# A change to a kernel

A Trainium2 kernel in Tile for eight cores. Each change is traced through the code before it is run; then its result is given, and at the end why.

## The inputs

From the reference program:

~~~python
D_MODEL = 1024
BATCH = 1
SEQ = 1024
DEPTH = 1
HEAD_DIM = 64
D_MIX = D_MODEL
A_GROUPS = 4
A_WIDTH = A_GROUPS * HEAD_DIM
B_HEADS = 12
B_WIDTH = B_HEADS * HEAD_DIM
CHUNK = 128
DILATED_CONFIGS = ((128, 1), (512, 4), (2048, 16))
NUM_BUCKETS = 32
MAX_DISTANCE = 2048
D_FF = 2816
CONV_WIDTH = 3
IN_COLS = 2 * A_WIDTH + 3 * B_WIDTH
NORM_EPS = 1e-6
NEG_INF = -1e30
kernel_name = "hybrid_gmlp_dilated_attn_convffn"
_first_inputs = setup_float32
_narrow_inputs = setup_float32
~~~

The reference program's inputs, by name, type and shape, before any split over the cores:

~~~text
x: bfloat16 [1, 1024, 1024]
norm_mix_pre: bfloat16 [1, 1024]
norm_mix_post: bfloat16 [1, 1024]
norm_ffn_pre: bfloat16 [1, 1024]
norm_ffn_post: bfloat16 [1, 1024]
w_in: bfloat16 [1, 1024, 2816]
ln_v_gain: bfloat16 [1, 4, 64]
ln_v_bias: bfloat16 [1, 4, 64]
spatial_w: bfloat16 [1, 4, 128, 128]
spatial_b: bfloat16 [1, 4, 128]
rel_bias: bfloat16 [32, 12]
w_out: bfloat16 [1, 1024, 1024]
w_gate: bfloat16 [1, 1024, 2816]
w_up: bfloat16 [1, 1024, 2816]
conv_w: bfloat16 [1, 3, 2816]
conv_b: bfloat16 [1, 2816]
w_down: bfloat16 [1, 2816, 1024]
~~~

## The kernel

This version passes the check below.

~~~python
import math
import numpy as np
import ml_dtypes
from concourse import mybir
import concourse.bass as bass
from concourse.libnrt import PhysicalAddress, get_dma_mask_from_physical, logical_to_physical_core_id
BF = mybir.dt.bfloat16
F32 = mybir.dt.float32
ACT = mybir.ActivationFunctionType
ALU = mybir.AluOpType
AX = mybir.AxisListType
NEG = -1e30
EPS = 1e-6
DILS = (1, 4, 16)
def input_shard_spec():
    return {}
def _bucket(dist):
    d = np.maximum(dist, 1).astype(np.float32)
    large = 16 + (np.log(d / np.float32(16)) / np.float32(math.log(2048 / 16)) * np.float32(16))
    large = np.minimum(large.astype(np.int32), 31)
    return np.where(dist < 16, dist, large)
def _consts():
    bf = ml_dtypes.bfloat16
    eye = np.eye(128, dtype=np.float32)
    flip = eye[::-1].copy()
    perm2 = np.zeros((4, 128, 128), np.float32)
    for r in range(4):
        for i in range(128):
            perm2[r, i, 4 * (i % 32) + r] = 1
    perm3 = np.zeros((8, 128, 128), np.float32)
    for c in range(8):
        for j in range(128):
            perm3[c, j, 8 * (j % 16) + c] = 1
    triu = np.triu(np.ones((128, 128), np.float32))
    mats = np.concatenate([eye, flip, triu] + list(perm2) + list(perm3), axis=1).astype(bf)
    p = np.arange(128)
    mask2 = (p[:, None] // 32 == np.arange(4)[None]).astype(np.float32)
    mask3 = (p[:, None] // 16 == np.arange(8)[None]).astype(np.float32)
    mask3h = ((p[:, None] - 64) // 16 == np.arange(4)[None]).astype(np.float32)
    masks = np.concatenate([mask2, mask3, mask3h], axis=1).astype(bf)
    onehot = np.zeros((33, 3, 384), np.float32)
    j = np.arange(384)
    for c, dil in enumerate(DILS):
        rel = j - 127
        ok = (rel >= 0) & (rel <= 128)
        if c == 2:
            ok = ok & (rel % 2 == 0) & (rel < 128)
            rel = rel // 2
        b = _bucket(np.clip(rel, 0, 128) * dil)
        for jj in range(384):
            if ok[jj]:
                onehot[b[jj], c, jj] = 1
            else:
                onehot[32, c, jj] = NEG
    corev = np.zeros((8, 128, 4), np.float32)
    for r in range(8):
        s = r % 2
        corev[r, :, 0] = NEG * (1 - s)
        corev[r, :, 1] = np.where(p >= 64, NEG * (1 - s), 0.0)
        corev[r, :, 2] = 1.0 if r > 0 else 0.0
    return mats, masks, onehot.reshape(33, 1152).astype(bf), corev
def kernel(tc, ins, outs):
    nc = tc.nc
    mats_np, masks_np, onehot_np, corev_np = _consts()
    mats_d = nc.inline_tensor(mats_np, "c_mats")
    masks_d = nc.inline_tensor(masks_np, "c_masks")
    onehot_d = nc.inline_tensor(onehot_np, "c_onehot")
    corev_d = nc.inline_tensor(corev_np, "c_core")
    bias_d = nc.dram_tensor("bias_scratch", [2, 1152], BF)
    PE = mybir.EngineType.PE
    SP = mybir.EngineType.SP
    E = mybir.EngineType
    x = ins["x"][0]
    w_in = ins["w_in"][0].rearrange("(k p) c -> p k c", p=128)
    RG = [list(range(8))]
    with (
        tc.tile_pool(name="main", bufs=1) as mp,
        tc.tile_pool(name="rot", bufs=3) as rot,
        tc.tile_pool(name="ga", bufs=1) as ga,
        tc.tile_pool(name="psum", bufs=5, space=bass.MemoryType.PSUM) as pp,
        tc.tile_pool(name="psumo", bufs=1, space=bass.MemoryType.PSUM) as po,
        tc.manual_schedule(engines={PE, SP, E.Activation, E.DVE, E.Pool}),
    ):
        def ps(shape, dt=F32, name="ps"):
            return pp.tile(shape, dt, name=name, tag="ps")
        ident = mp.tile([128, 128], BF, name="ident")
        xts = [ga.tile([128, 1024], BF, name=f"xt{i}", offset=i * 2048) for i in range(8)]
        vecs = mp.tile([104, 128], BF, name="vecs")
        nc.sync.dma_start(out=xts[0][:], in_=x[0:128, :])
        nc.scalar.dma_start(out=ident[:], in_=mats_d[:, 0:128])
        nc.sync.dma_start(out=xts[1][:], in_=x[128:256, :])
        nc.scalar.dma_start(out=vecs[0:8, :], in_=ins["norm_mix_pre"][0].rearrange("(k p) -> k p", p=128))
        w_up = mp.tile([128, 8, 2816], BF, name="w_up")
        wo = mp.tile([128, 8, 1024], BF, name="wo", tag="wo")
        mats = mp.tile([128, 14, 128], BF, name="mats")
        masks = mp.tile([128, 16], BF, name="masks")
        corev = mp.tile([128, 4], F32, name="corev")
        rb = mp.tile([33, 2], BF, name="rb")
        wsp = mp.tile([128, 128], BF, name="wsp")
        bsb = mp.tile([128, 128], BF, name="bsb")
        lng = mp.tile([128, 2, 64], BF, name="lng")
        gpost = mp.tile([128, 3, 1024], BF, name="gpost")
        xown = mp.tile([128, 1024], BF, name="xown")
        hank = mp.tile([128, 2, 3, 256], BF, name="hank")
        vcol = mp.tile([128, 104], F32, name="vcol")
        mhalf = mp.tile([128, 8], F32, name="mhalf")
        recv2 = mp.tile([128, 8, 128], BF, name="recv2")
        recv1 = mp.tile([128, 4, 128], BF, name="recv1")
        hT = ga.tile([128, 8, 1024], BF, name="hT", offset=16384)
        wi = ga.tile([128, 8, 512], BF, name="wi", offset=32768)
        onehot = ga.tile([33, 1152], BF, name="onehot", offset=40960)
        ep = tc.tile_pool(name="early", bufs=1)
        early = ep.__enter__()
        QT = early.tile([128, 1024], BF, name="QT")
        KT = early.tile([128, 1024], BF, name="KT")
        QTp = early.tile([64, 1536], BF, name="QTp")
        KTp = early.tile([64, 1536], BF, name="KTp")
        VTp = early.tile([128, 1536], BF, name="VTp")
        QTw = early.tile([128, 1024], BF, name="QTw")
        KTw = early.tile([128, 1024], BF, name="KTw")
        VTw = early.tile([128, 1024], BF, name="VTw")
        ssq = early.tile([128, 8], F32, name="ssq")
        rstd = early.tile([128, 8], F32, name="rstd")
        bsv = early.tile([2, 1152], BF, name="bsv")
        Hm = early.tile([128, 2, 128], BF, name="Hm")
        H3m = early.tile([128, 128], BF, name="H3m")
        send2 = early.tile([128, 8, 128], BF, name="send2")
        guv = early.tile([128, 512], BF, name="guv")
        send1 = early.tile([64, 8, 128], BF, name="send1")
        ap_ = tc.tile_pool(name="att", bufs=1)
        att = ap_.__enter__()
        nc.vector.memset(mhalf[:], -0.5)
        nc.vector.memset(rb[:], 1.0)
        wz = mp.tile([128, 256], BF, name="wz")
        nc.vector.memset(wz[:], 0.0)
        for t in (QTp, KTp):
            nc.vector.memset(t[:, 0:512], 0.0)
        nc.vector.memset(VTp[64:128, 0:512], 0.0)
        for t in (QT, QTw):
            nc.vector.memset(t[64:65, :], 0.0)
        for t in (KT, KTw):
            nc.gpsimd.memset(t[64:65, :].bitcast(F32), float(np.array([0x3F803F80], np.uint32).view(np.float32)[0]))
        nc.scalar.preload_act_table(ACT.Gelu_apprx_tanh)
        pid = nc.partition_id()
        half = pid % 2
        pair = pid // 2
        nc.gpsimd.dma_start(out=onehot[:], in_=onehot_d[:, :])
        nc.gpsimd.dma_start(out=rb[0:32, 0:1], in_=ins["rel_bias"][:, bass.ds(pid, 1)])
        nc.gpsimd.dma_start(out=rb[0:32, 1:2], in_=ins["rel_bias"][:, bass.ds(pair + 8, 1)])
        nc.gpsimd.dma_start(out=corev[:], in_=corev_d[bass.ds(pid, 1), :, :].rearrange("a p c -> (a p) c"))
        for i in range(2, 4):
            nc.sync.dma_start(out=xts[i][:], in_=x[i * 128:(i + 1) * 128, :])
        cols = [512 + pid * 64, 512 + 512 + pair * 64,
                1280 + pid * 64, 1280 + 512 + pair * 64,
                2048 + pid * 64, 2048 + 512 + pair * 64,
                256 + pair * 64, pair * 64]
        for ci in range(0, 4):
            nc.sync.dma_start(out=wi[:, :, ci * 64:(ci + 1) * 64], in_=w_in[:, :, bass.ds(cols[ci], 64)])
        for i in range(4, 8):
            nc.sync.dma_start(out=xts[i][:], in_=x[i * 128:(i + 1) * 128, :])
        for ci in range(4, 8):
            nc.sync.dma_start(out=wi[:, :, ci * 64:(ci + 1) * 64], in_=w_in[:, :, bass.ds(cols[ci], 64)])
        paced = []
        def load(out, in_):
            d = nc.sync.dma_start(out=out, in_=in_)
            if len(paced) >= 2:
                tc.add_manual_dep(d.ins, paced[-2].ins.name,
                                  mybir.DependencyInfo(mybir.DependencyClass.Sync, mybir.DependencyReason.DATA),
                                  reason="pace")
            paced.append(d)
        flip = mats[:, 0, :]
        triu = mats[:, 1, :]
        perm2 = [mats[:, 2 + r, :] for r in range(4)]
        perm3 = [mats[:, 6 + c, :] for c in range(8)]
        mask2 = masks[:, 0:4]
        mask3 = masks[:, 4:12]
        mask3h = masks[:, 12:16]
        kneg = corev[:, 0:1]
        kneg3 = corev[:, 1:2]
        V = {}
        for cfg in ("1", "2", "3"):
            V[cfg] = att.tile([128, 8, 2, 128], BF, name=f"V{cfg}")
        z = {}
        for nm, nq in (("h", 4), ("f", 8)):
            z[nm] = att.tile([128, nq, 65], BF, name=f"z{nm}")
        vn = att.tile([128, 4, 128], BF, name="vn")
        def warm(n):
            p = ps([128, 512], F32, "warm")
            for _ in range(n):
                nc.tensor.matmul(p[:, 0:256], wz[:, 0:128], wz[:], start=True, stop=True, skip_group_check=True)
        warm(18)
        def rstd_of(out, src, n, scale):
            nc.vector.tensor_scalar(out, src, scale, EPS, op0=ALU.mult, op1=ALU.add)
            nc.gpsimd.tensor_tensor(out, out, mhalf[:, 0:n], op=ALU.pow)
        hs_ = {}
        def sq_stage(i):
            sq = rot.tile([128, 1024], BF, name="sq", tag="sq", bufs=2)
            nc.scalar.activation(sq[:], xts[i][:], ACT.Square, scale=1.0 / 32, accum_out=ssq[:, i:i + 1])
            rstd_of(rstd[:, i:i + 1], ssq[:, i:i + 1], 1, 1.0)
        def h_stage(i):
            h = rot.tile([128, 1024], BF, name="h", tag="h", bufs=3)
            nc.vector.tensor_scalar(h[:], xts[i][:], rstd[:, i:i + 1], None, op0=ALU.mult)
            hs_[i] = h
        def t_stage(i, act=False):
            pt = ps([128, 8, 128], BF, "pt")
            for k in range(8):
                nc.tensor.transpose(pt[:, k, :], hs_[i][:, k * 128:(k + 1) * 128], ident[:])
            dst = hT[:, :, i * 128:(i + 1) * 128]
            if act:
                nc.scalar.copy(out=dst, in_=pt[:])
            else:
                nc.vector.tensor_copy(out=dst, in_=pt[:])
        def inproj(th, g, ks=range(8)):
            ks = list(ks)
            p = ps([128, 512])
            for k in ks:
                nc.tensor.matmul(p[:], wi[:, k, g * 128:(g + 1) * 128], hT[:, k, th * 512:(th + 1) * 512], start=k == ks[0], stop=k == ks[-1])
            return p
        def evac(th, g, p):
            sl = slice(th * 512, (th + 1) * 512)
            slp = slice(512 + th * 512, 1024 + th * 512)
            if g == 0:
                nc.scalar.mul(QT[0:64, sl], p[0:64, :], 0.125)
                nc.vector.tensor_scalar(QTp[:, slp], p[64:128, :], 0.125, None, op0=ALU.mult)
            elif g == 1:
                nc.scalar.copy(out=KT[0:64, sl], in_=p[0:64, :])
                nc.vector.tensor_copy(out=KTp[:, slp], in_=p[64:128, :])
            else:
                nc.scalar.copy(out=VTw[0:64, sl], in_=p[0:64, :])
                nc.vector.tensor_copy(out=VTp[64:128, slp], in_=p[64:128, :])
        def fold(c0, c1, ks, eng):
            for k in ks:
                if eng == "act":
                    nc.scalar.mul(wi[:, k, c0:c1], wi[:, k, c0:c1], vcol[:, k:k + 1])
                else:
                    e = nc.vector if eng == "dve" else nc.gpsimd
                    e.tensor_scalar(wi[:, k, c0:c1], wi[:, k, c0:c1], vcol[:, k:k + 1], None, op0=ALU.mult)
        def bias_vectors():
            for c in range(3):
                pb = ps([2, 384], F32, f"pb{c}")
                nc.tensor.matmul(pb[:], rb[:], onehot[:, c * 384:(c + 1) * 384], start=True, stop=True)
                nc.scalar.copy(out=bsv[:, c * 384:(c + 1) * 384], in_=pb[:])
        for i in range(6):
            if i < 4:
                sq_stage(i)
            if 1 <= i <= 4:
                h_stage(i - 1)
            if i >= 2:
                t_stage(i - 2)
            if i == 2:
                pv = ps([128, 8], BF, "pv")
                nc.tensor.transpose(pv[0:128, 0:8], vecs[0:8, :], ident[0:8, 0:8])
                nc.vector.tensor_copy(out=vcol[:, 0:8], in_=pv[:, 0:8])
            if i == 3:
                fold(0, 256, range(4, 8), "act")
                bias_vectors()
        fold(0, 256, range(4), "dve")
        nc.sync.dma_start(out=bias_d[:, :], in_=bsv[:])
        nc.sync.dma_start(out=mats[:], in_=mats_d[:, 128:1920].rearrange("p (a b) -> p a b", b=128))
        nc.sync.dma_start(out=masks[:], in_=masks_d[:, :])
        for h in range(2):
            nc.sync.dma_start(out=hank[:, h, :, :], in_=bass.AP(bias_d, h * 1152, [[1, 128], [384, 3], [1, 256]]))
        nc.sync.dma_start(out=vecs[8:16, :], in_=ins["norm_ffn_pre"][0].rearrange("(k p) -> k p", p=128))
        nc.sync.dma_start(out=vecs[16:38, :], in_=ins["conv_b"][0].rearrange("(k p) -> k p", p=128))
        nc.sync.dma_start(out=vecs[38:104, :], in_=ins["conv_w"][0].rearrange("t (k p) -> (t k) p", p=128))
        nc.sync.dma_start(out=wsp[:], in_=ins["spatial_w"][0][bass.ds(pair, 1), :, :].rearrange("a t s -> (a t) s"))
        nc.sync.dma_start(out=bsb[64:128, :], in_=ins["spatial_b"][0][bass.ds(pair, 1), :].to_broadcast([64, 128]))
        nc.sync.dma_start(out=lng[:, 0, :], in_=ins["ln_v_gain"][0][bass.ds(pair, 1), :].to_broadcast([128, 64]))
        nc.sync.dma_start(out=lng[:, 1, :], in_=ins["ln_v_bias"][0][bass.ds(pair, 1), :].to_broadcast([128, 64]))
        k40 = (4, 5, 6, 7, 0, 1, 2, 3)
        p00 = inproj(0, 0, k40)
        for i in range(4, 8):
            sq_stage(i)
        h_stage(4)
        evac(0, 0, p00)
        t_stage(4)
        p01 = inproj(0, 1, k40)
        h_stage(5)
        h_stage(6)
        t_stage(5)
        h_stage(7)
        t_stage(6)
        evac(0, 1, p01)
        t_stage(7, True)
        p10 = inproj(1, 0)
        p11 = inproj(1, 1)
        evac(1, 0, p10)
        fold(256, 512, range(4), "act")
        evac(1, 1, p11)
        fold(256, 512, range(4, 8), "pool")
        for nm in z:
            nc.gpsimd.memset(z[nm][:], 0.0)
        nc.gpsimd.memset(send2[:], 0.0)
        nc.gpsimd.memset(vn[:, :, 0:64], 0.0)
        for cfg in V:
            nc.gpsimd.memset(V[cfg][:, :, :, 64:128], 1.0)
        nc.vector.tensor_copy(out=QTw[0:64, :], in_=QTp[:, bass.ds(half * 512, 1024)])
        nc.vector.tensor_copy(out=KTw[0:64, :], in_=KTp[:, bass.ds(half * 512, 1024)])
        H3 = [hank[:, h, 2, 0:128] for h in range(2)]
        for c in range(2):
            nc.vector.tensor_scalar(Hm[:, c, :], hank[:, 1, c, 128:256], kneg, None, op0=ALU.add)
        nc.vector.tensor_scalar(H3m[:], H3[1], kneg3, None, op0=ALU.add)
        def b4(t):
            return t.rearrange("p (a r) -> p r a", r=4)
        def b8(t):
            return t.rearrange("p (j c) -> p c j", c=8)
        K = 65
        sgc = dict(skip_group_check=True)
        def sbank(dst, tiles, width):
            p = ps([128, len(tiles), width], F32, "s")
            for j, (q, k, bias) in enumerate(tiles):
                nc.tensor.matmul(p[:, j, :], q, k, start=True, stop=False, **sgc)
                for c0, H in bias:
                    nc.tensor.matmul(p[:, j, c0:c0 + 128], H, flip, start=False, stop=False, **sgc)
            nc.vector.tensor_reduce(dst, p[:], axis=AX.X, op=ALU.max)
        m1, m2, m3 = {}, {}, {}
        for nm, nq in (("h", 4), ("f", 8)):
            m1[nm] = att.tile([128, nq], F32, name=f"m1{nm}")
            m2[nm] = att.tile([128, nq], BF, name=f"m2{nm}")
            m3[nm] = att.tile([128, 8], BF, name=f"m3{nm}")
        def max_spread(nm, nq, mask3x):
            nn = nq // 4
            R2 = att.tile([128, 4, nn, 4], BF, name=f"R2{nm}")
            R3 = att.tile([128, 8, nq], BF, name=f"R3{nm}")
            nc.vector.tensor_tensor(
                R2[:], m2[nm][:].rearrange("p (n r) -> p r n", r=4).unsqueeze(3).to_broadcast([128, 4, nn, 4]),
                mask2.unsqueeze(1).unsqueeze(1).to_broadcast([128, 4, nn, 4]), op=ALU.mult)
            nc.vector.tensor_tensor(
                R3[:], m3[nm][:].unsqueeze(2).to_broadcast([128, 8, nq]),
                mask3x.unsqueeze(1).to_broadcast([128, 8, nq]), op=ALU.mult)
            return R2, R3
        def max_perm(nm, nq, R2, R3):
            pm = ps([128, 2, nq], F32, "pm")
            for r in range(4):
                nc.tensor.matmul(pm[:, 0, :], perm2[r], R2[:, r].rearrange("p n j -> p (n j)"), start=r == 0, stop=r == 3, **sgc)
            for c in range(8):
                nc.tensor.matmul(pm[:, 1, :], perm3[c], R3[:, c], start=c == 0, stop=c == 7, **sgc)
            mm = att.tile([128, nq], F32, name=f"mm{nm}")
            nc.vector.tensor_tensor(mm[:], m1[nm][:], pm[:, 0, :], op=ALU.max)
            nc.vector.tensor_tensor(mm[:], mm[:], pm[:, 1, :], op=ALU.max)
            nc.vector.tensor_scalar(z[nm][:, :, 64:65], mm[:].unsqueeze(2), -1.0, None, op0=ALU.mult)
        def max_rows(nm, nq, q_dst):
            for hf in range(nq // 4):
                pr = ps([65, 512], F32, "pr")
                for n in range(4):
                    nc.tensor.matmul(pr[:, n * 128:(n + 1) * 128], z[nm][:, hf * 4 + n, :], ident[:], start=True, stop=True, **sgc)
                if hf == 0:
                    nc.scalar.copy(out=q_dst[64:65, hf * 512:(hf + 1) * 512], in_=pr[64:65, :])
                else:
                    nc.vector.tensor_copy(out=q_dst[64:65, hf * 512:(hf + 1) * 512], in_=pr[64:65, :])
        def kq_group(items):
            p = ps([128, 512], F32, "st")
            off = 0
            offs = []
            for (k, q, H, n, _) in items:
                nc.tensor.matmul(p[:, off:off + n], k, q, start=True, stop=False, **sgc)
                nc.tensor.matmul(p[:, off:off + n], flip, H, start=False, stop=True, **sgc)
                offs.append(off)
                off += n
            P = rot.tile([128, 512], BF, name="P", tag="P", bufs=4)
            nc.scalar.activation(P[:, 0:off], p[:, 0:off], ACT.Exp)
            return (P, offs, items)
        def pv_group(P, offs, items, started):
            for o0, (_, _, _, n, (Vt, outl)) in zip(offs, items):
                for (bank, out, cols) in outl:
                    rhs = cols(P[:, o0:o0 + n])
                    nc.tensor.matmul(out, Vt, rhs, start=bank not in started, stop=False, **sgc)
                    started.add(bank)
        Hf1, Hf2 = hank[:, 0, 0, :], hank[:, 0, 1, :]
        Hh1, Hh2 = hank[:, 1, 0, :], hank[:, 1, 1, :]
        q4, k4 = b4(QT[:]), b4(KT[:])
        q16, k16 = b8(QT[:]), b8(KT[:])
        qw4, kw4 = b4(QTw[:]), b4(KTw[:])
        qw16, kw16 = b8(QTw[:]), b8(KTw[:])
        def f1(n):
            q = QT[0:K, n * 128:(n + 1) * 128]
            if n == 0:
                return (q, KT[0:K, 0:128], [(0, Hf1[:, 0:128])])
            return (q, KT[0:K, (n - 1) * 128:(n + 1) * 128], [(0, Hf1[:, 128:256]), (128, Hf1[:, 0:128])])
        def f2(n, r):
            q = q4[0:K, r, n * 128:(n + 1) * 128]
            if n == 0:
                return (q, k4[0:K, r, 0:128], [(0, Hf2[:, 0:128])])
            return (q, k4[0:K, r, :], [(0, Hf2[:, 128:256]), (128, Hf2[:, 0:128])])
        def f3(c):
            return (q16[0:K, c], k16[0:K, c], [(0, H3[0])])
        def h1(n):
            return (QTw[0:K, 512 + n * 128:640 + n * 128], KTw[0:K, 384 + n * 128:640 + n * 128],
                    [(0, Hm[:, 0, :] if n == 0 else Hh1[:, 128:256]), (128, Hh1[:, 0:128])])
        def h2(r):
            return (qw4[0:K, r, 128:256], kw4[0:K, r, :], [(0, Hm[:, 1, :]), (128, Hh2[:, 0:128])])
        def h3(c):
            return (qw16[0:K, c], kw16[0:K, c], [(0, H3m[:])])
        same = lambda a: a
        Oh = po.tile([128, 512], F32, name="Oh")
        Of = [po.tile([128, 512], F32, name=f"Of{b}") for b in range(2)]
        Vf = lambda cfg, b: V[cfg][:, b, 0, :]
        Vh = lambda cfg, b: V[cfg][:, b, 1, :]
        itH = []
        Oh4 = Oh[:].rearrange("p (a r) -> p r a", r=4)
        Oh16 = Oh[:].rearrange("p (j c) -> p c j", c=8)
        for b in range(3, 8):
            kk = KTw[0:K, b * 128:(b + 1) * 128]
            if b == 3:
                itH.append((kk, QTw[0:K, 512:640], Hm[:, 0, :], 128, (Vh("1", b), [(0, Oh[:, 0:128], same)])))
            else:
                n = min(256, 1024 - b * 128)
                itH.append((kk, QTw[0:K, b * 128:b * 128 + n], Hh1[:, 0:n], n,
                            (Vh("1", b), [(0, Oh[:, (b - 4) * 128:(b - 4) * 128 + n], same)])))
        for r in range(4):
            for b in range(2):
                itH.append((kw4[0:K, r, b * 128:(b + 1) * 128], qw4[0:K, r, 128:256],
                            Hm[:, 1, :] if b == 0 else Hh2[:, 0:128], 128,
                            (Vh("2", b * 4 + r), [(0, Oh4[:, r, :], same)])))
        for c in range(8):
            itH.append((kw16[0:K, c], qw16[0:K, c, 64:128], H3m[:, 64:128], 64,
                        (Vh("3", c), [(0, Oh16[:, c], same)])))
        itF = []
        Of4 = [o[:].rearrange("p (a r) -> p r a", r=4) for o in Of]
        Of16 = [o[:].rearrange("p (j c) -> p c j", c=8) for o in Of]
        for c in range(8):
            itF.append((k16[0:K, c], q16[0:K, c], H3[0], 128,
                        (Vf("3", c), [(0, Of16[0][:, c], lambda a: a[:, 0:64]),
                                      (1, Of16[1][:, c], lambda a: a[:, 64:128])])))
        for r in range(4):
            itF.append((k4[0:K, r, 0:128], q4[0:K, r, :], Hf2[:, 0:256], 256,
                        (Vf("2", r), [(0, Of4[0][:, r, :], lambda a: a[:, 0:128]), (1, Of4[1][:, r, :], lambda a: a[:, 128:256])])))
            itF.append((k4[0:K, r, 128:256], q4[0:K, r, 128:256], Hf2[:, 0:128], 128,
                        (Vf("2", 4 + r), [(1, Of4[1][:, r, :], same)])))
        for b in range(8):
            n = min(256, 1024 - b * 128)
            kk = KT[0:K, b * 128:(b + 1) * 128]
            if b == 3:
                outl = [(0, Of[0][:, 384:512], lambda a: a[:, 0:128]), (1, Of[1][:, 0:128], lambda a: a[:, 128:256])]
            else:
                outl = [(b // 4, Of[b // 4][:, (b % 4) * 128:(b % 4) * 128 + n], same)]
            itF.append((kk, QT[0:K, b * 128:b * 128 + n], Hf1[:, 0:n], n, (Vf("1", b), outl)))
        def groups(items):
            out, cur, w = [], [], 0
            for it in items:
                if w + it[3] > 512:
                    out.append(cur)
                    cur, w = [], 0
                cur.append(it)
                w += it[3]
            out.append(cur)
            return out
        def exp_phase(items, fill={}):
            started = set()
            fl = []
            gs = groups(items)
            for i, g in enumerate(gs):
                fl.append(kq_group(g))
                if i in fill:
                    fill[i]()
                if i >= 2:
                    pv_group(*fl[i - 2], started)
            for j in range(max(0, len(gs) - 2), len(gs)):
                pv_group(*fl[j], started)
        def normalize(dst, O):
            rd = att.tile([64, 512], F32, name="rd", tag="rd", bufs=2)
            nc.scalar.activation(rd[:], O[64:128, :], ACT.Ln)
            nc.scalar.activation(rd[:], rd[:], ACT.Exp, scale=-1.0)
            nc.vector.tensor_tensor(dst, O[0:64, :].rearrange("p (c t) -> p c t", c=4),
                                    rd[:].rearrange("p (c t) -> p c t", c=4), op=ALU.mult)
        sbank(m1["f"][:, 0:1], [f1(0)], 128)
        sbank(m1["f"][:, 1:3], [f1(1), f1(2)], 256)
        for n in (0, 2):
            sbank(m1["h"][:, n:n + 2], [h1(n), h1(n + 1)], 256)
        for r in (0, 2):
            sbank(m2["h"][:, r:r + 2], [h2(r), h2(r + 1)], 256)
        puv = ps([128, 512], F32, "puv")
        for k in range(8):
            nc.tensor.matmul(puv[:], wi[:, k, 384:512], hT[:, k, bass.ds(half * 512, 512)], start=k == 0, stop=k == 7)
        nc.scalar.activation(guv[:], puv[:], ACT.Gelu_apprx_tanh)
        nc.scalar.preload_act_table_set("natural_log_exp_and_others")
        for c in (0, 4):
            sbank(m3["h"][:, c:c + 4], [h3(c + i) for i in range(4)], 128)
        Rh = max_spread("h", 4, mask3h)
        for th in range(2):
            evac(th, 2, inproj(th, 2))
        max_perm("h", 4, *Rh)
        nc.vector.tensor_copy(out=VTw[64:128, :], in_=VTp[64:128, bass.ds(half * 512, 1024)])
        w_gate = [ga.tile([128, 2816], BF, name=f"w_gate{k}", offset=k * 5632) for k in range(8)]
        load(wo[:, 0:4, :], ins["w_out"][0][256:768, :].rearrange("(p f) d -> p f d", f=4))
        load(wo[0:64, 4:8, :], ins["w_out"][0][768:1024, :].rearrange("(j c) d -> c j d", c=64))
        load(wo[64:128, 4:8, :], ins["w_out"][0][0:256, :].rearrange("(j c) d -> c j d", c=64))
        uv_ = ins["w_up"][0].rearrange("(k p) f -> p k f", p=128)
        gv_ = ins["w_gate"][0].rearrange("(k p) f -> p k f", p=128)
        for k in range(4):
            load(w_up[:, k, :], uv_[:, k, :])
        load(gpost[:, 0, :], ins["norm_mix_post"][0:1, :].to_broadcast([128, 1024]))
        load(gpost[:, 2, :], ins["norm_ffn_pre"][0:1, :].to_broadcast([128, 1024]))
        load(gpost[:, 1, :], ins["norm_ffn_post"][0:1, :].to_broadcast([128, 1024]))
        load(xown[:], x[bass.ds(pid * 128, 128), :])
        for k in range(4, 8):
            load(w_up[:, k, :], uv_[:, k, :])
        for k in range(8):
            load(w_gate[k][:], gv_[:, k, :])
        sbank(m1["f"][:, 3:5], [f1(3), f1(4)], 256)
        sbank(m1["f"][:, 5:7], [f1(5), f1(6)], 256)
        max_rows("h", 4, QTw[:, 512:1024])
        sbank(m1["f"][:, 7:8], [f1(7)], 256)
        sbank(m2["f"][:, 0:4], [f2(0, r) for r in range(4)], 128)
        for r in (0, 2):
            sbank(m2["f"][:, 4 + r:6 + r], [f2(1, r), f2(1, r + 1)], 256)
        for c in (0, 4):
            sbank(m3["f"][:, c:c + 4], [f3(c + i) for i in range(4)], 128)
        Rf = max_spread("f", 8, mask3)
        VTv = VTw[:]
        for cfg, blocks in (("1", lambda b: VTv[:, b * 128:(b + 1) * 128]),
                            ("2", lambda b: b4(VTv)[:, b % 4, (b // 4) * 128:(b // 4) * 128 + 128]),
                            ("3", lambda b: b8(VTv)[:, b, :])):
            pt = ps([128, 8, 128], BF, "vt")
            for b in range(8):
                nc.tensor.transpose(pt[:, b, :], blocks(b), ident[:])
            eng = nc.scalar.copy if cfg != "2" else nc.vector.tensor_copy
            eng(out=V[cfg][:, :, :, 0:64], in_=pt[:].rearrange("p b (h d) -> p b h d", h=2))
        pg = ps([128, 6, 128], BF, "pg")
        for c in range(4):
            nc.tensor.transpose(pg[:, c, :], guv[:, c * 128:(c + 1) * 128], ident[:])
        nc.tensor.transpose(pg[:, 4, :], wsp[:], ident[:])
        nc.tensor.transpose(pg[0:128, 5, 0:104], vecs[:, :], ident[0:104, 0:104])
        wT = att.tile([128, 128], BF, name="wT")
        pvt = att.tile([128, 4, 64], F32, name="pvt")
        nc.vector.tensor_copy(out=pvt[:], in_=pg[:, 0:4, 0:64])
        nc.vector.tensor_tensor(wT[:], pg[:, 4, :], triu, op=ALU.mult)
        nc.vector.tensor_copy(out=vcol[:, 8:104], in_=pg[:, 5, 8:104])
        def gmlp_norm():
            bst = att.tile([128, 4, 6], F32, name="bst")
            mv = att.tile([128, 4, 2], F32, name="mv")
            vr = att.tile([128, 4], F32, name="vr")
            for c in range(4):
                nc.vector.bn_stats(bst[:, c, :], pvt[:, c, 0:64])
                nc.vector.bn_aggr(mv[:, c, :], bst[:, c, :])
            rstd_of(vr[:], mv[:, :, 1], 4, 1.0)
            vh = att.tile([128, 4, 64], F32, name="vh")
            for c in range(4):
                nc.vector.tensor_scalar(vh[:, c, :], pvt[:, c, 0:64], mv[:, c, 0:1], vr[:, c:c + 1], op0=ALU.subtract, op1=ALU.mult)
            nc.gpsimd.tensor_tensor(vh[:], vh[:], lng[:, 0:1, :].to_broadcast([128, 4, 64]), op=ALU.mult)
            nc.gpsimd.tensor_tensor(vn[:, :, 64:128], vh[:], lng[:, 1:2, :].to_broadcast([128, 4, 64]), op=ALU.add)
        exp_phase(itH, {0: lambda: max_perm("f", 8, *Rf), 2: lambda: max_rows("f", 8, QT)})
        gmlp_norm()
        normalize(send2[0:64, bass.ds(half * 4, 4), :], Oh)
        def gmlp_mix():
            pz = ps([128, 4, 128], F32, "pz")
            for c in range(4):
                nc.tensor.matmul(pz[:, c, :], vn[:, c, :], wT[:], start=True, stop=True, **sgc)
            zt = att.tile([128, 4, 128], F32, name="zt")
            nc.vector.tensor_tensor(zt[64:128], pz[64:128], bsb[64:128, :].unsqueeze(1).to_broadcast([64, 4, 128]), op=ALU.add)
            nc.vector.tensor_tensor(send2[64:128, bass.ds(half * 4, 4), :], zt[64:128],
                                    guv[64:128, :].rearrange("p (c t) -> p c t", c=4), op=ALU.mult)
        exp_phase(itF, {6: gmlp_mix})
        with tc.collective(replica_groups=RG, shared_outs=[recv2[:]], sems=1) as cc:
            inc = cc.remote_dma_broadcast_einops(recv2[:], send2[:], remote_sem=cc.sems[0], rearrange="R p S t -> S p R t")
            cc.wait_inc(cc.sems[0], inc, acquire=[recv2[:]])
        for b in range(2):
            normalize(send1[:, b * 4:(b + 1) * 4, :], Of[b])
        with tc.collective(replica_groups=RG, shared_outs=[recv1[:]], sems=1) as cc:
            inc = cc.remote_dma_broadcast_einops(recv1[:], send1[:], remote_sem=cc.sems[0],
                                                 rearrange="R (p f) S t -> S (R p) f t", sizes={"f": 4})
            cc.wait_inc(cc.sems[0], inc, acquire=[recv1[:]])
        ap_.__exit__(None, None, None)
        ep.__exit__(None, None, None)
        lp = tc.tile_pool(name="late", bufs=1, reuse_waits="tile")
        late = lp.__enter__()
        w_down = []
        dv = ins["w_down"][0].rearrange("(f p) d -> p f d", p=128)
        for f0 in range(0, 22, 3):
            f1_ = min(22, f0 + 3)
            wt = late.tile([128, f1_ - f0, 1024], BF, name=f"w_down{f0}")
            load(wt[:], dv[:, f0:f1_, :])
            w_down += [wt[:, j, :] for j in range(f1_ - f0)]
        st = late.tile([128, 16], F32, name="st")
        sqx = rot.tile([128, 1024], BF, name="sqx", tag="sq", bufs=2)
        nc.scalar.activation(sqx[:], xown[:], ACT.Square, scale=1.0 / 32, accum_out=st[:, 10:11])
        nc.vector.tensor_scalar(st[:, 10:11], st[:, 10:11], EPS, None, op0=ALU.add)
        warm(12)
        xs = rot.tile([128, 4, 128], BF, name="xs", tag="P", bufs=4)
        r2v = recv2[:].rearrange("p (j a) t -> p j a t", a=2)
        nc.vector.tensor_tensor(xs[:], r2v[:, :, 0, :], r2v[:, :, 1, :], op=ALU.add)
        pyp = ((0, 512), (512, 768), (768, 1024))
        py = [ps([128, c1 - c0], F32, "py") for c0, c1 in pyp]
        for p, (c0, c1) in zip(py, pyp):
            for j in range(4):
                nc.tensor.matmul(p[:], xs[:, j, :], wo[:, 4 + j, c0:c1], start=j == 0, stop=False)
        warm(14)
        for p, (c0, c1) in zip(py, pyp):
            for f in range(4):
                nc.tensor.matmul(p[:], recv1[:, f, :], wo[:, f, c0:c1], start=False, stop=f == 3)
        def rsqrt_act(out, src, bias=0.0):
            nc.scalar.activation(out, src, ACT.Ln, bias=bias)
            nc.scalar.activation(out, out, ACT.Exp, scale=-0.5)
        col = lambda i: st[:, i:i + 1]
        tb = rot.tile([128, 1024], BF, name="tb", tag="sq", bufs=2)
        for n, (c0, c1) in enumerate(pyp):
            sq = rot.tile([128, 512], BF, name="sq2", tag="sq2", bufs=2)
            nc.vector.tensor_tensor(tb[:, c0:c1], py[n][:], gpost[:, 0, c0:c1], op=ALU.mult)
            nc.scalar.activation(sq[:, 0:c1 - c0], py[n][:], ACT.Square, scale=1.0 / 32, accum_out=col(n))
            sq = rot.tile([128, 512], BF, name="sq4", tag="sq2", bufs=2)
            junk = rot.tile([128, 512], BF, name="junk", tag="h", bufs=3)
            nc.vector.tensor_tensor_reduce(junk[:, 0:c1 - c0], tb[:, c0:c1], xown[:, c0:c1], 2.0 / 1024, 0.0 if n == 0 else col(3 + n),
                                           op0=ALU.mult, op1=ALU.add, accum_out=col(4 + n))
            if n == 2:
                rsqrt_act(col(3), col(2), col(0))
            nc.scalar.activation(sq[:, 0:c1 - c0], tb[:, c0:c1], ACT.Square, scale=1.0 / 32, accum_out=col(7 + n))
            if n == 1:
                nc.vector.tensor_scalar(col(0), col(0), col(1), EPS, op0=ALU.add, op1=ALU.add)
                nc.vector.tensor_tensor(col(7), col(7), col(8), op=ALU.add)
        nc.vector.tensor_scalar(col(9), col(9), col(7), col(3), op0=ALU.add, op1=ALU.mult)
        nc.vector.tensor_scalar(col(9), col(9), col(6), col(3), op0=ALU.add, op1=ALU.mult)
        nc.vector.tensor_scalar(col(9), col(9), col(10), EPS, op0=ALU.add, op1=ALU.max)
        rsqrt_act(col(11), col(9))
        nc.scalar.preload_act_table(ACT.Gelu_apprx_tanh)
        dg = late.tile([128, 2, 128], BF, name="dg")
        nc.vector.tensor_scalar(dg[:, 1, :], ident[:], col(11), None, op0=ALU.mult)
        nc.vector.tensor_scalar(dg[:, 0, :], ident[:], col(11), col(3), op0=ALU.mult, op1=ALU.mult)
        warm(14)
        h2T = late.tile([128, 8, 130], BF, name="h2T")
        for k0, k1, act in ((0, 4, False), (4, 6, False), (6, 8, True)):
            pt2 = ps([128, 4, 128], F32, "pt2")
            for k in range(k0, k1):
                nc.tensor.matmul(pt2[:, k - k0, :], xown[:, k * 128:(k + 1) * 128], dg[:, 1, :], start=True, stop=False, **sgc)
                nc.tensor.matmul(pt2[:, k - k0, :], tb[:, k * 128:(k + 1) * 128], dg[:, 0, :], start=False, stop=True, **sgc)
            if act:
                for k in range(k0, k1):
                    nc.scalar.mul(h2T[:, k, 2:130], pt2[:, k - k0, :], vcol[:, 8 + k:9 + k])
            else:
                nc.vector.tensor_tensor(h2T[:, k0:k1, 2:130], pt2[:, 0:k1 - k0, :],
                                        vcol[:, 8 + k0:8 + k1].unsqueeze(2).to_broadcast([128, k1 - k0, 128]), op=ALU.mult)
        hs = late.tile([128, 8, 2], BF, name="hs")
        nc.vector.tensor_copy(out=hs[:], in_=h2T[:, :, 128:130])
        hr = late.tile([128, 8, 16], BF, name="hr")
        with tc.collective(replica_groups=RG, shared_outs=[hr[:]], sems=1) as cc:
            inc = cc.remote_dma_broadcast_einops(hr[:], hs[:].rearrange("p k t -> p (k t)"), remote_sem=cc.sems[0], repeat="R p f -> S p R f")
            cc.wait_inc(cc.sems[0], inc, acquire=[hr[:]])
        x1 = late.tile([128, 1024], F32, name="x1")
        for n, (c0, c1) in enumerate(pyp):
            sl = slice(c0, c1)
            nc.vector.scalar_tensor_tensor(x1[:, sl], py[n][:], col(3), gpost[:, 0, sl], op0=ALU.mult, op1=ALU.mult)
            nc.vector.tensor_tensor(x1[:, sl], x1[:, sl], xown[:, sl], op=ALU.add)
        nc.vector.tensor_scalar(h2T[:, :, 0:2], hr[:, bass.ds((pid + 7) % 8, 1), :].rearrange("p a (k t) -> p (a k) t", t=2),
                                corev[:, 2:3], None, op0=ALU.mult)
        gath = mp.tile([128, 8, 1024], BF, name="gath", tag="wo")
        nc.gpsimd.memset(gath[:].bitcast(F32), 0.0)
        gg = late.tile([128, 22, 128], BF, name="gg")
        gu = late.tile([128, 22, 128], BF, name="gu")
        def up_mm(f0, f1x):
            p = ps([128, 4, 128], F32, "up")
            for f in range(f0, f1x):
                for k in range(8):
                    nc.tensor.matmul(p[:, f - f0, :], w_up[:, k, f * 128:(f + 1) * 128], h2T[:, k, 2:130],
                                     start=k == 0, stop=k == 7, **sgc)
            return p
        def gate(f0, f1x, ub):
            n = f1x - f0
            p = ps([128, 3, 130], F32, "gate")
            for f in range(f0, f1x):
                for k in range(8):
                    nc.tensor.matmul(p[:, f - f0, :], w_gate[k][:, f * 128:(f + 1) * 128], h2T[:, k, :],
                                     start=k == 0, stop=k == 7, **sgc)
            a = rot.tile([128, 3, 128], F32, name="ca", tag="ca", bufs=3)
            for f in range(f0, f1x):
                j = f - f0
                cw = [vcol[:, 38 + t * 22 + f:39 + t * 22 + f] for t in range(3)]
                nc.scalar.activation(a[:, j, :], p[:, j, 2:130], ACT.Identity, bias=vcol[:, 16 + f:17 + f], scale=cw[2])
            for t in (1, 0):
                for f in range(f0, f1x):
                    j = f - f0
                    nc.vector.scalar_tensor_tensor(a[:, j, :], p[:, j, t:t + 128], vcol[:, 38 + t * 22 + f:39 + t * 22 + f], a[:, j, :],
                                                   op0=ALU.mult, op1=ALU.add)
            return f0, f1x, a
        def gelu(f0, f1x, a):
            nc.scalar.activation(gg[:, f0:f1x, :], a[:, 0:f1x - f0, :], ACT.Gelu_apprx_tanh)
        ub = gu
        for f0 in (0, 4):
            p = up_mm(f0, f0 + 4)
            nc.scalar.copy(out=ub[:, f0:f0 + 4, :], in_=p[:])
        pend = []
        def G(i):
            pend.append(gate(i * 3, min(22, i * 3 + 3), ub))
            if len(pend) == 2:
                gelu(*pend.pop(0))
        def U(i):
            f0, f1x = i * 4, min(22, i * 4 + 4)
            p = up_mm(f0, f1x)
            nc.vector.tensor_tensor(gu[:, f0:f1x, :], p[:, 0:f1x - f0, :], gg[:, f0:f1x, :], op=ALU.mult)
        def early_u(f0):
            nc.vector.tensor_tensor(gu[:, f0:f0 + 4, :], gg[:, f0:f0 + 4, :], ub[:, f0:f0 + 4, :], op=ALU.mult)
        G(0)
        G(1)
        G(2)
        early_u(0)
        G(3)
        early_u(4)
        G(4)
        U(2)
        G(5)
        G(6)
        U(3)
        G(7)
        gelu(*pend.pop(0))
        nc.scalar.preload_act_table_set("natural_log_exp_and_others")
        U(4)
        U(5)
        ob = rot.tile([128, 1024], BF, name="ob", tag="sq", bufs=2)
        pieces = ((0, 512), (512, 896), (896, 1024))
        ts = []
        for i, (c0, c1) in enumerate(pieces):
            pd = ps([128, c1 - c0], F32, "pd")
            for f in range(22):
                nc.tensor.matmul(pd[:], gu[:, f, :], w_down[f][:, c0:c1], start=f == 0, stop=f == 21, **sgc)
            sq = rot.tile([128, 512], BF, name="sq5", tag="sq2", bufs=2)
            nc.scalar.activation(sq[:, 0:c1 - c0], pd[:], ACT.Square, scale=1.0 / 32, accum_out=col(12 + i))
            if i == 0:
                nc.vector.tensor_scalar(col(0), col(12), EPS, None, op0=ALU.add)
            if i == 1:
                nc.vector.tensor_tensor(col(0), col(0), col(13), op=ALU.add)
            t = rot.tile([128, 512], F32, name="nrm", tag="h", bufs=3)
            nc.vector.tensor_tensor(t[:, 0:c1 - c0], pd[:], gpost[:, 1, c0:c1], op=ALU.mult)
            ts.append(t)
        rsqrt_act(col(15), col(14), col(0))
        for t, (c0, c1) in zip(ts, pieces):
            nc.vector.scalar_tensor_tensor(ob[:, c0:c1], t[:, 0:c1 - c0], col(15), x1[:, c0:c1], op0=ALU.mult, op1=ALU.add)
        nc.sync.dma_start(out=outs[0][0][0:128, :], in_=ob[:])
        with tc.collective(replica_groups=RG, shared_outs=[gath[:]], sems=2) as cc:
            for arm in tc.SwitchCoreId([E.Pool], n=256):
                rank = arm.logical % 8
                phys = [logical_to_physical_core_id((arm.logical - rank + r) % 128, arm.node_id_4, trn_type="TRN2") for r in range(8)]
                masks_ = [get_dma_mask_from_physical(pr, phys[0]) for pr in phys]
                pa = PhysicalAddress.from_phys(phys[0], node_id=arm.node_id_4)
                for n in range(2 if rank else 0):
                    sl = slice(n * 512, (n + 1) * 512)
                    cc.remote_dma(gath[:, rank, sl], ob[:, sl], remote_sem=cc.sems[n], pid=pa.pnc, routing_id=pa.rid,
                                  dma_engine_mask=masks_[rank])
                if rank == 0:
                    cc.wait_entry_barrier(synchronizes=[gath[:]])
                    for n in range(2):
                        cc.wait_inc(cc.sems[n], sum(bin(m).count("1") for m in masks_[1:]),
                                    acquire=[gath[:, :, n * 512:(n + 1) * 512]])
        for n in range(2):
            sl = slice(n * 512, (n + 1) * 512)
            nc.sync.dma_start(out=outs[0][0].rearrange("(r p) d -> p r d", p=128)[:, 1:8, sl], in_=gath[:, 1:8, sl])
        lp.__exit__(None, None, None)
~~~

## The check

Each version is built for the chip and then run in the instruction-level simulator with its race detector on. The run must end, and the outputs must be finite and agree with the reference within bounds. A version can fail by a data race, a semaphore race, a deadlock, NaN or inf, wrong values, a read of memory that it has not written, or a refusal by the build. The simulator fills memory that was never written with NaN and refuses most reads of bytes that still belong to an earlier tile. Tile gives a tile its slot at its first write; tiles of one tag take their slots in the order in which the code first writes them, while other ready work may be reordered; a deadlock over slots is found when the kernel is built.

## Change 1, to the kernel above

~~~diff
--- before.py
+++ after.py
@@ -161,8 +161,12 @@
         for ci in range(4, 8):
             nc.sync.dma_start(out=wi[:, :, ci * 64:(ci + 1) * 64], in_=w_in[:, :, bass.ds(cols[ci], 64)])
         paced = []
-        def load(out, in_):
+        def load(out, in_, after=None):
             d = nc.sync.dma_start(out=out, in_=in_)
+            if after is not None:
+                tc.add_manual_dep(d.ins, after.ins.name,
+                                  mybir.DependencyInfo(mybir.DependencyClass.Sync, mybir.DependencyReason.DATA),
+                                  reason="the exchange goes first")
             if len(paced) >= 2:
                 tc.add_manual_dep(d.ins, paced[-2].ins.name,
                                   mybir.DependencyInfo(mybir.DependencyClass.Sync, mybir.DependencyReason.DATA),
@@ -196,7 +200,8 @@
         def sq_stage(i):
             sq = rot.tile([128, 1024], BF, name="sq", tag="sq", bufs=2)
             nc.scalar.activation(sq[:], xts[i][:], ACT.Square, scale=1.0 / 32, accum_out=ssq[:, i:i + 1])
-            rstd_of(rstd[:, i:i + 1], ssq[:, i:i + 1], 1, 1.0)
+            nc.gpsimd.tensor_scalar(rstd[:, i:i + 1], ssq[:, i:i + 1], EPS, None, op0=ALU.add)
+            nc.gpsimd.tensor_tensor(rstd[:, i:i + 1], rstd[:, i:i + 1], mhalf[:, 0:1], op=ALU.pow)
         def h_stage(i):
             h = rot.tile([128, 1024], BF, name="h", tag="h", bufs=3)
             nc.vector.tensor_scalar(h[:], xts[i][:], rstd[:, i:i + 1], None, op0=ALU.mult)
@@ -252,9 +257,8 @@
                 nc.tensor.transpose(pv[0:128, 0:8], vecs[0:8, :], ident[0:8, 0:8])
                 nc.vector.tensor_copy(out=vcol[:, 0:8], in_=pv[:, 0:8])
             if i == 3:
-                fold(0, 256, range(4, 8), "act")
                 bias_vectors()
-        fold(0, 256, range(4), "dve")
+        fold(0, 256, range(8), "dve")
         nc.sync.dma_start(out=bias_d[:, :], in_=bsv[:])
         nc.sync.dma_start(out=mats[:], in_=mats_d[:, 128:1920].rearrange("p (a b) -> p a b", b=128))
         nc.sync.dma_start(out=masks[:], in_=masks_d[:, :])
@@ -267,27 +271,26 @@
         nc.sync.dma_start(out=bsb[64:128, :], in_=ins["spatial_b"][0][bass.ds(pair, 1), :].to_broadcast([64, 128]))
         nc.sync.dma_start(out=lng[:, 0, :], in_=ins["ln_v_gain"][0][bass.ds(pair, 1), :].to_broadcast([128, 64]))
         nc.sync.dma_start(out=lng[:, 1, :], in_=ins["ln_v_bias"][0][bass.ds(pair, 1), :].to_broadcast([128, 64]))
-        k40 = (4, 5, 6, 7, 0, 1, 2, 3)
-        p00 = inproj(0, 0, k40)
         for i in range(4, 8):
             sq_stage(i)
         h_stage(4)
+        h_stage(5)
+        p00 = inproj(0, 0)
+        t_stage(4)
+        h_stage(6)
         evac(0, 0, p00)
-        t_stage(4)
-        p01 = inproj(0, 1, k40)
-        h_stage(5)
-        h_stage(6)
         t_stage(5)
         h_stage(7)
+        p01 = inproj(0, 1)
         t_stage(6)
+        t_stage(7, True)
         evac(0, 1, p01)
-        t_stage(7, True)
+        fold(256, 512, range(4), "act")
+        fold(256, 512, range(4, 8), "pool")
         p10 = inproj(1, 0)
         p11 = inproj(1, 1)
         evac(1, 0, p10)
-        fold(256, 512, range(4), "act")
         evac(1, 1, p11)
-        fold(256, 512, range(4, 8), "pool")
         for nm in z:
             nc.gpsimd.memset(z[nm][:], 0.0)
         nc.gpsimd.memset(send2[:], 0.0)
@@ -457,12 +460,14 @@
                     pv_group(*fl[i - 2], started)
             for j in range(max(0, len(gs) - 2), len(gs)):
                 pv_group(*fl[j], started)
-        def normalize(dst, O):
-            rd = att.tile([64, 512], F32, name="rd", tag="rd", bufs=2)
-            nc.scalar.activation(rd[:], O[64:128, :], ACT.Ln)
-            nc.scalar.activation(rd[:], rd[:], ACT.Exp, scale=-1.0)
-            nc.vector.tensor_tensor(dst, O[0:64, :].rearrange("p (c t) -> p c t", c=4),
-                                    rd[:].rearrange("p (c t) -> p c t", c=4), op=ALU.mult)
+        def normalize(pairs):
+            rds = [att.tile([64, 512], F32, name="rd", tag="rd", bufs=2) for _ in pairs]
+            for rd, (dst, O) in zip(rds, pairs):
+                nc.scalar.activation(rd[:], O[64:128, :], ACT.Ln)
+            for rd, (dst, O) in zip(rds, pairs):
+                nc.scalar.activation(rd[:], rd[:], ACT.Exp, scale=-1.0)
+                nc.vector.tensor_tensor(dst, O[0:64, :].rearrange("p (c t) -> p c t", c=4),
+                                        rd[:].rearrange("p (c t) -> p c t", c=4), op=ALU.mult)
         sbank(m1["f"][:, 0:1], [f1(0)], 128)
         sbank(m1["f"][:, 1:3], [f1(1), f1(2)], 256)
         for n in (0, 2):
@@ -495,7 +500,7 @@
         load(xown[:], x[bass.ds(pid * 128, 128), :])
         for k in range(4, 8):
             load(w_up[:, k, :], uv_[:, k, :])
-        for k in range(8):
+        for k in range(5):
             load(w_gate[k][:], gv_[:, k, :])
         sbank(m1["f"][:, 3:5], [f1(3), f1(4)], 256)
         sbank(m1["f"][:, 5:7], [f1(5), f1(6)], 256)
@@ -541,7 +546,7 @@
             nc.gpsimd.tensor_tensor(vn[:, :, 64:128], vh[:], lng[:, 1:2, :].to_broadcast([128, 4, 64]), op=ALU.add)
         exp_phase(itH, {0: lambda: max_perm("f", 8, *Rf), 2: lambda: max_rows("f", 8, QT)})
         gmlp_norm()
-        normalize(send2[0:64, bass.ds(half * 4, 4), :], Oh)
+        normalize([(send2[0:64, bass.ds(half * 4, 4), :], Oh)])
         def gmlp_mix():
             pz = ps([128, 4, 128], F32, "pz")
             for c in range(4):
@@ -554,12 +559,14 @@
         with tc.collective(replica_groups=RG, shared_outs=[recv2[:]], sems=1) as cc:
             inc = cc.remote_dma_broadcast_einops(recv2[:], send2[:], remote_sem=cc.sems[0], rearrange="R p S t -> S p R t")
             cc.wait_inc(cc.sems[0], inc, acquire=[recv2[:]])
-        for b in range(2):
-            normalize(send1[:, b * 4:(b + 1) * 4, :], Of[b])
+        normalize([(send1[:, b * 4:(b + 1) * 4, :], Of[b]) for b in range(2)])
         with tc.collective(replica_groups=RG, shared_outs=[recv1[:]], sems=1) as cc:
             inc = cc.remote_dma_broadcast_einops(recv1[:], send1[:], remote_sem=cc.sems[0],
                                                  rearrange="R (p f) S t -> S (R p) f t", sizes={"f": 4})
+            sent1 = cc.last_trigger
             cc.wait_inc(cc.sems[0], inc, acquire=[recv1[:]])
+        for k in range(5, 8):
+            load(w_gate[k][:], gv_[:, k, :], after=sent1)
         ap_.__exit__(None, None, None)
         ep.__exit__(None, None, None)
         lp = tc.tile_pool(name="late", bufs=1, reuse_waits="tile")
@@ -593,20 +600,24 @@
             nc.scalar.activation(out, out, ACT.Exp, scale=-0.5)
         col = lambda i: st[:, i:i + 1]
         tb = rot.tile([128, 1024], BF, name="tb", tag="sq", bufs=2)
+        def reads_only(a, b):
+            tc.declare_no_dep(a.ins, b.ins, reason="both only read the bank")
         for n, (c0, c1) in enumerate(pyp):
             sq = rot.tile([128, 512], BF, name="sq2", tag="sq2", bufs=2)
-            nc.vector.tensor_tensor(tb[:, c0:c1], py[n][:], gpost[:, 0, c0:c1], op=ALU.mult)
-            nc.scalar.activation(sq[:, 0:c1 - c0], py[n][:], ACT.Square, scale=1.0 / 32, accum_out=col(n))
+            d = nc.vector.tensor_tensor(tb[:, c0:c1], py[n][:], gpost[:, 0, c0:c1], op=ALU.mult)
+            a = nc.scalar.activation(sq[:, 0:c1 - c0], py[n][:], ACT.Square, scale=1.0 / 32, accum_out=col(n))
+            reads_only(a, d)
+        for n, (c0, c1) in enumerate(pyp):
             sq = rot.tile([128, 512], BF, name="sq4", tag="sq2", bufs=2)
             junk = rot.tile([128, 512], BF, name="junk", tag="h", bufs=3)
+            if n == 0:
+                nc.vector.tensor_scalar(col(0), col(0), col(1), EPS, op0=ALU.add, op1=ALU.add)
             nc.vector.tensor_tensor_reduce(junk[:, 0:c1 - c0], tb[:, c0:c1], xown[:, c0:c1], 2.0 / 1024, 0.0 if n == 0 else col(3 + n),
                                            op0=ALU.mult, op1=ALU.add, accum_out=col(4 + n))
-            if n == 2:
+            nc.scalar.activation(sq[:, 0:c1 - c0], tb[:, c0:c1], ACT.Square, scale=1.0 / 32, accum_out=col(7 + n))
+            if n == 0:
                 rsqrt_act(col(3), col(2), col(0))
-            nc.scalar.activation(sq[:, 0:c1 - c0], tb[:, c0:c1], ACT.Square, scale=1.0 / 32, accum_out=col(7 + n))
-            if n == 1:
-                nc.vector.tensor_scalar(col(0), col(0), col(1), EPS, op0=ALU.add, op1=ALU.add)
-                nc.vector.tensor_tensor(col(7), col(7), col(8), op=ALU.add)
+        nc.vector.tensor_tensor(col(7), col(7), col(8), op=ALU.add)
         nc.vector.tensor_scalar(col(9), col(9), col(7), col(3), op0=ALU.add, op1=ALU.mult)
         nc.vector.tensor_scalar(col(9), col(9), col(6), col(3), op0=ALU.add, op1=ALU.mult)
         nc.vector.tensor_scalar(col(9), col(9), col(10), EPS, op0=ALU.add, op1=ALU.max)
~~~

### Trace

1. The hunks, in diff order.
- `load` gains `after`, an extra Sync edge on an SP DMA.
- `sq_stage`: the eps add moves from VectorE to GpSimd; touches `ssq`, `rstd`, `mhalf`.
- `fold(0, 256, ...)`: all eight k go to VectorE; touches `wi` columns 0:256 and `vcol`.
- The second half of the front end is reordered; tags `h` (3), `sq` (2), `ps` (5); `inproj(0, *)` uses k order 0..7.
- `normalize` takes a list of pairs; tag `rd` (2).
- `w_gate[5..7]` load after the second exchange, with `after=sent1`.
- The post-mix loop is split in two; `reads_only` removes an edge between two readers of each `py[n]`; columns of `st`, tag `sq2` (2).

2. `sq_stage`. Old: `rstd_of(..., 1, 1.0)` gives ssq*1.0+EPS, then pow. New: `nc.gpsimd.tensor_scalar(rstd, ssq, EPS, None, op0=ALU.add)` and the same pow. The value is equal. Operands are SBUF F32, so GpSimd can reach them. Could the second Pool instruction read stale bytes of the first? The Trainium skill warns only about partitions that a different Q7 core wrote; here each core reads its own 16 partitions, and Tile tracks the read-after-write on `rstd` as well. `ssq` comes from ACT through `accum_out`, a tracked write. Closed.

3. Fold. `vcol[:, 0:8]` is written at i == 2, before the fold in the text. `fold(0, 256, range(8), "dve")` covers k 0..7, so no k is left unscaled and none is scaled twice. `p00 = inproj(0, 0)` reads `wi[:, k, 0:128]` afterwards. Columns 256:512 are folded (act 0..3, pool 4..7) before `puv` and `inproj(th, 2)`. Closed.

4. Slots of tag `h` under the fixed order. In the first loop h0..h3 are written and t0..t3 read them.
- h4 takes h1's slot (t1 earlier), h5 takes h2's (t2 earlier).
- h6 takes h3's (t3, in the loop's i = 5).
- h7 takes h4's: `t_stage(4)` stands above `h_stage(7)`.
Could VectorE wait on PE while PE waits on VectorE? VectorE: h4, h5, copy of t4, h6, evac(0,0), copy of t5, h7, copy of t6, evac(0,1). PE: p00, t4, t5, p01, t6, t7. t4 needs h4, t5 needs h5, t6 needs h6, t7 needs h7: each is earlier on VectorE than anything that waits for the transpose. ACT has sq4..7, evac(0,0), the copy of t7, evac(0,1), folds; no wait on a later VectorE line. No cycle.

5. PSUM slots there. Live in turn: p00 with pt4; pt5; then p01 with pt6 and pt7. In text order, at most three of the five `ps` slots. p00 reads `hT[:, k, 0:512]`, written by t0..t3; p10 and p11 read 512:1024 after t4..t7. Closed.

6. `normalize`. First call: one rd, slot 0. Second call: rd1 takes slot 1, rd2 takes slot 0, whose reader (the mult into `send2`) stands earlier. First writes are the two Ln activations, in list order. Then each rd gets Exp and its mult, so the values are unchanged. Closed by `bufs=2`.

7. `w_gate[5..7]`. Offsets 28160 to 45056 cover the ends of `hT`, `wi` and `onehot`, whose readers all precede. The first readers are the `gate` matmuls, later in the text, and the loads cover 0..4 and 5..7, so all eight are written. Could SP hang on `sent1`? The trigger needs `send1`, which needs `Of`, which depends on no load held behind these three. Pacing uses `paced[-2]`, always an earlier DMA. `cc.last_trigger` is not defined in the printed lines; nothing is guessed about it.

8. The arithmetic of the split loop. a0..a2 fill col 0..2. At n = 0 VectorE makes col0 = col0+col1+EPS, after a0 and a1; `rsqrt_act(col(3), col(2), col(0))` follows on ACT, after a2. The dot-product chain: col4 from 0.0, col5 from col4, col6 from col5. The squares go to col 7, 8, 9; then col7 += col8 after the loop, and the three final lines are as before. No column is read before its write.

9. Slots of `sq2`: six tiles in a row with two slots, all written by ACT and read by none, so reuse is in ACT order. `tb` is fully written in pass one and read in pass two. Closed.

10. `reads_only`. The lines are `d = nc.vector.tensor_tensor(tb[:, c0:c1], py[n][:], ...)` and `a = nc.scalar.activation(sq[...], py[n][:], ACT.Square, ..., accum_out=col(n))`, then `tc.declare_no_dep(a.ins, b.ins, ...)`. Does something else order a and d? For n = 0, both wait for `py[0]`'s f = 3 matmul. d0 writes `tb` and reads `gpost`; a0 writes `sq2` and col0. They share no SBUF bytes, so no other edge exists. VectorE's work before d0 is the `xs` add, long done, since the matmuls needed it; ACT's earlier work is the square of `xown`. So both engines are free when the bank is complete, and start together.

11. Is read against read harmless? `py[0]` is [128, 512] F32: 2048 bytes, one full bank over all four quadrants. The Trainium skill (PSUM) says that two engines on one bank and quadrant at once collide, reads against reads included; it measures ScalarE-read with VectorE-read raising the error in 20 of 20 executes and readers getting wrong data. The stated reason "both only read the bank" is not a defence under that rule. The removed edge was the one that serialized the pair, as Tile does for same-bank accesses of two engines.

12. The other pairs. For n = 1 and 2 the banks are other `ps` slots, `py[1]` and `py[2]`. d1 follows d0 and a1 follows a0 on engines of similar rate, so they can meet again in one bank. The later `x1` reads of `py[n]` are on VectorE and the declaration does not name them; their edges to a(n) stay.

13. Weighing. Values, slots, the PE/VectorE order and the delayed loads all close. What is left is the unordered pair of readers on each `py[n]` bank: certain to be unordered by the printed lines, and likely to overlap in time. What stays uncertain is whether the race detector counts two reads of one bank as a conflict; if it counts only pairs with a write, nothing else found here would stop the version. By the bank rule, the forecast is a PSUM bank conflict between a0 and d0.

Verdict before the run: it fails with a data race (chance of passing: 42 in 100).

### Result

The version failed with a data race.

~~~text
concourse.bass_interp.WorkerRaceCondition: Worker process crashed during simulation: 1 (exit code 1), 2 (exit code 1), 3 (exit code 1), 4 (exit code 1), 5 (exit code 1), 6 (exit code 1), 7 (exit code 1), 8 (exit code 1)
Worker 1 raised bass_rust.PsumBankConflict: PSUM bank conflict (core 0): Activation READ(py_1044) and the earlier DVE READ(pz_940) both use PSUM bank 3, partitions 64-95, and nothing orders them: the earlier instruction is DVE instruction #90 and engine Activation is only synchronized with DVE instructions through #89. Two engines may not access one 2048-byte PSUM bank within the same 32-partition quadrant at the same time, reads included and whether or not their bytes overlap (here partitions 64-127 on DVE and 0-127 on Activation): the bank is one single-ported RAM per partition and the hardw [cut]
Prior Instruction I-946 : DVE TensorTensor wait:S[PE_88]>=432 out=[dt.float32@zt_945_set+32768:[[512, 64], [1, 512]]] in=[dt.float32@pz_940_set+32768:[[512, 64], [1, 512]], dt.bfloat16@bsb_132_set+8192:[[128, 64], [0, 4], [1, 128]]] op=AluOpType.add  update:S[DVE_88]++1 layer=timed_kernel
Current Instruction I-1089 : ACT Activation out=[dt.bfloat16@sq2_1087_set:[[512, 128], [1, 512]], dt.float32@st_1025_set:[[16, 128], [1, 1]]] in=[dt.float32@py_1044_set:[[512, 128], [1, 512]], 0, 0.03125, 0] func=ActivationFunctionType.Square  update:S[Activation_88]++1 layer=timed_kernel
Prior Instruction Traceback:
File "kernel.py", line 558, in kernel
exp_phase(itF, {6: gmlp_mix})
File "kernel.py", line 458, in exp_phase
fill[i]()
~~~

## Trying a fix

The message sets ACT's `Square` read of `py_1044` against the earlier DVE #90, the `zt` add's read of `pz_940`, in bank 3; ACT is synchronized with DVE only through #89. Its end is cut. From `pz` the `ps` tiles run pz, groups 7, 8, 9, warm, py: five slots later `py[0]` takes `pz`'s bank. Its matmuls read `xs`, a DVE result later than #90, so an activation waiting for them would be ordered. I-1089 prints no wait; likely its order behind the matmuls came only through `d`, and `reads_only(a, d)` cut it. Step 10 saw only the pair on `py[n]`. Restoring that edge for every `n` orders a0 behind #90 and also keeps the two readers of all three banks apart. A wait for `pz` alone would leave those pairs colliding, so the declaration goes for every `n`.

~~~diff
--- before.py
+++ after.py
@@ -601,11 +601,8 @@
         col = lambda i: st[:, i:i + 1]
         tb = rot.tile([128, 1024], BF, name="tb", tag="sq", bufs=2)
-        def reads_only(a, b):
-            tc.declare_no_dep(a.ins, b.ins, reason="both only read the bank")
         for n, (c0, c1) in enumerate(pyp):
             sq = rot.tile([128, 512], BF, name="sq2", tag="sq2", bufs=2)
-            d = nc.vector.tensor_tensor(tb[:, c0:c1], py[n][:], gpost[:, 0, c0:c1], op=ALU.mult)
-            a = nc.scalar.activation(sq[:, 0:c1 - c0], py[n][:], ACT.Square, scale=1.0 / 32, accum_out=col(n))
-            reads_only(a, d)
+            nc.vector.tensor_tensor(tb[:, c0:c1], py[n][:], gpost[:, 0, c0:c1], op=ALU.mult)
+            nc.scalar.activation(sq[:, 0:c1 - c0], py[n][:], ACT.Square, scale=1.0 / 32, accum_out=col(n))
         for n, (c0, c1) in enumerate(pyp):
             sq = rot.tile([128, 512], BF, name="sq4", tag="sq2", bufs=2)
~~~

Each `Square` again waits for the multiply on its bank, and that multiply waits for the matmuls, which follow DVE #90. No cycle arises: VectorE issues its three multiplies before it reads `col(0)` and `col(1)`, and they wait for no `Square`. Slots and sums stay as in the split loop. The front end has already run without an error. The remaining risk is a fault hidden later, such as in the delayed `w_gate` loads; none shows in the code. Chance of passing: 90 in 100.

The patched version passed the check.

The pass confirms that deleting both halves of `reads_only` is enough; the patched version was not run on a chip. It cures the fault and gives up only the declared overlap of each `Square` with its multiply. The message shows that the `Square` was not ordered behind the matmuls either: they follow the `xs` add, which is later than DVE #90, and Activation was synchronized only through #89. That their order had come only through the multiply is inferred; the pass agrees with it, since the patch adds no other wait. "they wait for no `Square`" holds for the Squares of `py`; `tb` reuses the slot that `sq_stage(7)`'s `Square` wrote. No other line declares a dependence away.

## Why change 1 failed

The rule is in the message and in the Trainium skill's PSUM page: two engines may not be unordered on one bank and quadrant, reads included. Before the change, each `Square` waited for the multiply on its bank, which also ordered it behind VectorE's earlier reads there. By that page, an overlap of `a` and `d` on a chip raises error 1004, and the readers mostly get wrong data; not run.

The trace in hindsight. The forecast was right. Steps 10 and 11 decided it: the declaration removes the edge, and two reads of one bank and quadrant conflict.

Step 13's forecast of the reported pair, "a PSUM bank conflict between a0 and d0", was wrong: the reported partner is the add on `pz`. The pair a0 and d0 also breaks the rule, but the run stopped before it could report it. The trace did not look at the bank's earlier tenant, although counting slots from `pz` reaches `py[0]`.

Step 10's "both wait for `py[0]`'s f = 3 matmul" is false for the `Square`: such a wait would have synchronized Activation with the `xs` add, past DVE #90. So its "start together" does not follow either; nothing kept the `Square` from reading the bank before the sums were complete.

Step 13's doubt whether two reads count is settled: they do. Step 7 left `cc.last_trigger` open; the build got past it, and the patched version passed with the delayed loads in place.

To carry over. When a change declares no dependence between two engines' reads of a PSUM tile, check that they use different banks or quadrants, or that something else orders them. Check also what order the lost edge gave against the matmuls that write the tile and against earlier tiles of the same bank.
